# A change to a kernel

A Trainium2 kernel in raw Bass. Each change is traced through the code before it is run; then its result is given, and at the end why.

## The inputs

From the reference program:

~~~python
D_MODEL = 1024
BATCH = 1
SEQ = 256
DEPTH = 2
GRID_W = 64
HEAD_DIM = 64
ROPE_THETA = 10000.0
PLE_DIM = 256
NORM_EPS = 1e-6
NEG_INF = -1e30
Q_BLOCK = 128
A_HEADS = 4
A_Q_RANK = 256
A_KV_RANK = 128
A_NOPE = 64
A_ROPE = 32
A_V = 64
B_HEADS = 4
B_KV_HEADS = 2
C_PATTERNS = ((128, 1), (512, 4), (2048, 16))
C_HEADS_PER_GROUP = 4
C_BLOCK = 64
D_HEADS = 4
D_KV_HEADS = 2
D_HALF_WINDOW = 128
D_BLOCK = 128
N_BRANCHES = 4
BRANCH_WIDTH = 256
A_COLS = A_Q_RANK + A_KV_RANK + A_ROPE
B_COLS = (B_HEADS + 2 * B_KV_HEADS) * HEAD_DIM
C_COLS = len(C_PATTERNS) * 3 * C_HEADS_PER_GROUP * HEAD_DIM
D_COLS = (D_HEADS + 2 * D_KV_HEADS) * HEAD_DIM
GATE_COLS = N_BRANCHES * D_MODEL
IN_COLS = A_COLS + B_COLS + C_COLS + D_COLS + GATE_COLS
SPLIT_POINTS = (A_COLS, A_COLS + B_COLS, A_COLS + B_COLS + C_COLS, A_COLS + B_COLS + C_COLS + D_COLS)
D_FF = 4096
N_EXPERTS = 8
TOP_K = 2
MOE_FF = 3584
MOE_BLOCK = 128
N_DENSE = (DEPTH + 1) // 2
N_MOE = DEPTH // 2
def setup_inputs(seed: int = 0) -> dict:
    key = jax.random.key(seed)
    ks = iter(jax.random.split(key, 32))
    f32 = jnp.float32
    def w(shape, fan_in):
        return jax.random.normal(next(ks), shape, f32) * (fan_in ** -0.5)
    def gain(shape):
        return 1.0 + 0.05 * jax.random.normal(next(ks), shape, f32)
    return {
        "x": jax.random.normal(next(ks), (BATCH, SEQ, D_MODEL), f32),
        "p": jax.random.normal(next(ks), (DEPTH, BATCH, SEQ, PLE_DIM), f32),
        "w_in": w((DEPTH, D_MODEL, IN_COLS), D_MODEL),
        "a_qa_g": gain((DEPTH, A_Q_RANK)),
        "a_kva_g": gain((DEPTH, A_KV_RANK)),
        "a_w_uq": w((DEPTH, A_Q_RANK, A_HEADS * (A_NOPE + A_ROPE)), A_Q_RANK),
        "a_w_ukv": w((DEPTH, A_KV_RANK, A_HEADS * (A_NOPE + A_V)), A_KV_RANK),
        "b_q_g": gain((DEPTH, HEAD_DIM)),
        "b_k_g": gain((DEPTH, HEAD_DIM)),
        "d_sink": 0.5 * jax.random.normal(next(ks), (DEPTH, D_HEADS), f32),
        "w_branch": w((DEPTH, N_BRANCHES, BRANCH_WIDTH, D_MODEL), BRANCH_WIDTH),
        "w_out": w((DEPTH, D_MODEL, D_MODEL), D_MODEL),
        "mix_pre_g": gain((DEPTH, D_MODEL)),
        "mix_post_g": gain((DEPTH, D_MODEL)),
        "ffn_pre_g": gain((DEPTH, D_MODEL)),
        "ffn_post_g": gain((DEPTH, D_MODEL)),
        "ffn_w_gate": w((N_DENSE, D_MODEL, D_FF), D_MODEL),
        "ffn_w_up": w((N_DENSE, D_MODEL, D_FF), D_MODEL),
        "ffn_w_down": w((N_DENSE, D_FF, D_MODEL), D_FF),
        "router_w": w((N_MOE, D_MODEL, N_EXPERTS), D_MODEL),
        "router_b": 0.01 * jax.random.normal(next(ks), (N_MOE, N_EXPERTS), f32),
        "moe_w_gate": w((N_MOE, N_EXPERTS, D_MODEL, MOE_FF), D_MODEL),
        "moe_w_up": w((N_MOE, N_EXPERTS, D_MODEL, MOE_FF), D_MODEL),
        "moe_w_down": w((N_MOE, N_EXPERTS, MOE_FF, D_MODEL), MOE_FF),
        "ple_w_proj": w((DEPTH, PLE_DIM, D_MODEL), PLE_DIM),
        "ple_w_gate": w((DEPTH, D_MODEL, D_MODEL), D_MODEL),
        "ple_post_g": gain((DEPTH, D_MODEL)),
    }
def setup_inputs(seed=0):
    import zlib
    import numpy as np
    out = dict(_drawn_inputs(seed))
    spreads = {}
    factors = {'d_sink': 3.395, 'router_b': 8.0}
    for name, (base, spread) in spreads.items():
        noise = np.random.default_rng([zlib.crc32(name.encode()), seed]).standard_normal(out[name].shape)
        drawn = base * np.exp(spread * noise) if base else spread * noise
        out[name] = __import__('jax').numpy.asarray(drawn.astype(out[name].dtype))
    for name, factor in factors.items():
        out[name] = (out[name] * factor).astype(out[name].dtype)
    return out
~~~

## The kernel

This version passes the check below. Parts that the changes do not touch are left out, as marked.

~~~python
from contextlib import ExitStack
import numpy as np
import concourse.bass as bass
from concourse import mybir
ALU = mybir.AluOpType
ACT = mybir.ActivationFunctionType
AX = mybir.AxisListType
F32 = mybir.dt.float32
F32R = mybir.dt.float32r
I32 = mybir.dt.int32
P = 128
D_MODEL, SEQ, DEPTH = 1024, 256, 2
NT = SEQ // P
NK = D_MODEL // P
# ... lines 15 to 29 left out
RING = 6
SLOT = 2048
WORK = 26432
# ... lines 33 to 62 left out
        half = dim // 2
# ... lines 64 to 74 left out
WIDE_Z = [(B0, 512), (A0, B0 - A0), (D0, 512), (C0, 512)]
NARROW_Z = [(c, 256) for c in range(C0 + 512, D0, 256)]
def mixer_steps():
    zn = [("z", s) for s in NARROW_Z]
    steps = [("z", WIDE_Z[0]), ("norm_b",)] + [("z", s) for s in WIDE_Z[1:3]] + [("square_a",), ("z", WIDE_Z[3])]
# ... lines 80 to 86 left out
    for j, (b, h) in enumerate(heads):
# ... lines 88 to 103 left out
        if b == "C" and not last_of_branch:
            steps += [("more", j + 1) + heads[j + 1]]
        if item:
            steps += [("swap", item)]
        if last_of_branch and j + 1 < len(heads):
            steps += [("score", j + 1) + heads[j + 1]]
    steps += [("fill", u) for u in range(fill, 32)]
    return steps
# ... lines 112 to 127 left out
def pv_places():
    after = {}
    for n, s in enumerate(MIXER):
# ... lines 131 to 133 left out
        after[n] = n
        if follows[0] in ("swap", "more", "score"):
# ... lines 136 to 154 left out
def statistics():
# ... lines 156 to 162 left out
    return {k: n for n, k in enumerate(order)}
STAT = statistics()
def exchange_uses():
# ... lines 166 to 171 left out
    for layer in range(DEPTH):
# ... lines 173 to 192 left out
        if layer % 2:
            for t in range(NT):
# ... lines 195 to 197 left out
                if t == 0:
                    add(layer, "proj", 0, 0)
                    add(layer, "proj", 0, 1)
            add(layer, "rank")
        else:
            for t, half in ((0, 0), (0, 1), (1, 0), (1, 1)):
                add(layer, "proj", t, half)
    return {u: n for n, u in enumerate(uses)}, beside_units
def exchange_banks():
    last, bank_of, prior = {0: None, 1: None, 2: None}, [], []
    before_units = {}
    for (layer, *name), n in USE.items():
# ... lines 210 to 212 left out
        bank = UP if name == ["proj", 1, 1] else min(allowed, key=lambda b: -1 if last[b] is None else last[b])
# ... lines 214 to 225 left out
    def __init__(self, sem, at=0):
        self.sem, self.at = sem, at
# ... lines 228 to 236 left out
        return X_COUNT(DEPTH - 1, 1, 0) + 2 * t + half
    return X_COUNT(DEPTH - 1, 1, 0) + 2 * NT + (t and 1 + half)
HALF_SQUARES = {(0, "ple", 1): 0, (DEPTH - 1, "fpost", 0): 1, (DEPTH - 1, "ple", 1): 2}
HALVES = [slice(0, 512), slice(512, 1024)]
def PARAMS(layer):
    return 16 * (11 * (layer + 1) + 3)
def wait_from(eng, sem, value):
    if not isinstance(value, int) or value > 0:
        eng.wait_ge(sem, value)
# ... lines 246 to 251 stand in the diff
        self.down_done, self.first_tile_done = sem("ff_down_done"), sem("ff_down_first_tile_done")
class ExpertPass:
    def __init__(self, sem, tag, slots, loads0):
        self.slots, self.loads0 = slots, loads0
        self.first_row = 0 if tag == "moe" else N_EXPERTS
        self.up_gate_hi, self.up_gate_split = sem(f"{tag}_up_gate_hi_ready"), sem(f"{tag}_up_gate_split")
        self.up_gate_used = sem(f"{tag}_up_gate_used")
        self.down_hi, self.down_split = sem(f"{tag}_down_hi_ready"), sem(f"{tag}_down_split")
        self.silu_ready = sem(f"{tag}_silu_ready")
        self.hidden_ready, self.turned = sem(f"{tag}_hidden_ready"), sem(f"{tag}_hidden_turned")
# ... lines 262 to 278 left out
def ring_plan():
    plan, at, loops = {}, 0, {}
    for layer in range(DEPTH):
        for s in MIXER:
# ... lines 283 to 286 left out
            if s[0] == "fill" and s[1] % 8 == 0:
                b = BRANCH_ID[BRANCH_ORDER[s[1] // 8]]
                for i in range(4):
                    plan[at] = (layer, "gate", b, i)
# ... lines 291 to 305 left out
FF_BLOCKS = 2 * CW // P
# ... lines 307 to 310 left out
def trunk(nc, args):
# ... lines 312 to 316 left out
    with ctx:
# ... lines 318 to 325 left out
        def sem(name):
            return ctx.enter_context(nc.semaphore(name))
# ... lines 328 to 333 left out
        hT = sb("hT", [P, NK, SEQ])
        work_at = place[0]
        work = sb("work", [P, WORK])
        def rounded(name, at, shape):
            return nc.alloc_sbuf_tensor_at(name, shape, F32R, offset=work_at + 4 * at)
# ... lines 339 to 346 left out
        rtr_w = sb("rtr_w", [P, NK, 8])
# ... lines 348 to 364 left out
        def carve(start=0):
            at = [start]
            def take(n):
                at[0] += n
                assert at[0] <= WORK
                return work[:, at[0] - n:at[0]]
# ... lines 371 to 379 left out
        take(NK * SEQ)
        oT = take(NK * SEQ)
        post_tmp = oT.rearrange("p (t d) -> p t d", t=NT)
        oT = oT.rearrange("p (b s) -> p b s", b=NK)
# ... lines 384 to 392 left out
        zT_hi = nc.alloc_sbuf_tensor_at("zT_hi", [P, NK, SEQ], F32R, offset=hT_at)
        zT_lo = rounded("zT_lo", 13376, [P, NK, SEQ])
        z_hi_w = rounded("z_hi_w", 15424, [P, 2, SLOT])
        on_qa, on_heads, on_kc = [rounded(f"narrow_hi{at}", at, [P, NK, CW]) for at in (7488, 16448, 19520)]
        NARROW_HI = [on_qa, on_kc, on_heads, on_kc, on_heads, on_kc, on_heads]
        gate_hi_low = rounded("gate_hi_low", 12096, [P, 2, 512])[:, :, :]
        gate_hi_b = rounded("gate_hi_b", 0, [P, NT, GATE0])[:, :, B0:C0]
        late_gate_hi = rounded("late_gate_hi", 1024, [P, 3, 2, 512])
        up_gate_hi_w = rounded("up_gate_hi_w", 0, [P, 4, SLOT])
        ple_tmp = work[:, 2048:4096].rearrange("p (t d) -> p t d", t=NT)
        weight_hi_w = rounded("weight_hi_w", 5120, [P, 4, SLOT])
        junk = work[:, 4096:4096 + D_MODEL]
        down_hi_w = rounded("down_hi_w", 8192, [P, 2, SLOT])
        down_lo_w = rounded("down_lo_w", 12288, [P, 2, SLOT])
        hidden_hi = rounded("hidden_hi", 16384, [P, 4, SEQ])
        hidden_lo = rounded("hidden_lo", 17408, [P, 4, SEQ])
        first_gate_lo = nc.alloc_sbuf_tensor_at("first_gate_lo", [P, SLOT], F32R, offset=cn_at + 4 * CONST_AT["mask"])
        take = carve(18432)
        hidden = take(2 * SEQ)
        silu = take(4 * SEQ)
# ... lines 413 to 421 stand in the diff
        back_sb = work[:, 13312:17408].rearrange("p (t n d) -> p t n d", t=NT, n=2)
        take = carve(25088)
        p_sb = take(NT * PLE_DIM).rearrange("p (t c) -> p t c", t=NT)
        pleT = take(2 * SEQ).rearrange("p (k s) -> p k s", k=2)
        halved = hT[:, :, :].rearrange("p k s -> p (k s)").rearrange("p (t d) -> p t d", t=NT)
        halved_1 = work[:, 25088:26112]
        first_part = p_sb.rearrange("p t c -> p (t c)")
        second_part = work[:, 19456:19968]
        ple_hi_0 = rounded("ple_hi_0", 0, [P, SLOT])
        fsum, second_rows = xn, work[:, 23040:25088].rearrange("p (t d) -> p t d", t=NT)
        last_y_hi, last_y_lo = rounded("last_y_hi", 25088, [P, D_MODEL]), rounded("last_y_lo", 22016, [P, D_MODEL])
        last_spread = rounded("last_spread", 18432 + 6 * SEQ, [P, SEQ])
        proj_w = work[:, 13376:15424].rearrange("p (k c) -> p k c", k=2)
# ... lines 435 to 451 left out
        ps = ctx.enter_context(nc.psum_tensor("ps", [P, 8, 512], F32))
        O_BANK = ps[:, 3, 0:SEQ].rearrange("p (h s) -> p h s", h=2)
        def acc(t):
            return ps[:, 4 + 2 * t:6 + 2 * t, :]
        GATE_BANK, TURN_BANK, UP_BANK, SPREAD_BANK = (ps[:, b, :] for b in range(4))
        BACK = [ps[:, 2:4, :], ps[:, 6:8, :]]
        GATHER = [ps[:, 6, :], ps[:, 7, :]]
# ... lines 459 to 485 left out
        half_ple_done, half_gate, half_prod, half_rows = [sem(f"second_tile_first_half_{n}") for n in ("ple", "gate", "product", "rows")]
# ... lines 487 to 506 left out
        ffn = FeedForward(sem)
# ... lines 508 to 513 left out
        def expert_lo(run, b, j):
            if run is main_pass and isinstance(b, int) and (b, j) == (0, 0):
# ... lines 516 to 519 left out
        def turn_banks(layer, kind, t):
            return ps[:, 0:2, :] if (layer, kind, t) == (DEPTH - 1, "xt", 0) else acc(t)
        def product_parts(parts, weights):
            return list(enumerate(((parts[0], weights[0]), (parts[0], weights[1]), (parts[1], weights[0]))))
# ... lines 524 to 533 left out
        def stream_slot(layer, n):
# ... lines 535 to 537 left out
            return WHERE[(layer, "gate", BRANCH_ID[BRANCH_ORDER[order]], c // 2)], c % 2
        def stream_part(slot, n, pair):
            if n < len(NARROW_Z):
                return slot.rearrange("p (k c) -> p k c", k=NK)[:, :, pair]
# ... lines 542 to 552 left out
        def released(pos):
# ... lines 554 to 557 left out
            if kind == "gate":
# ... lines 559 to 567 left out
        def _(sp):
            w_in_v = [w_in[l].rearrange("(k p) c -> p k c", p=P) for l in range(DEPTH)]
            def load(pos, after_over=False):
# ... lines 571 to 594 left out
                if prior >= 0:
# ... lines 596 to 601 left out
                    elif kind == "ple":
                        n = r[0]
                        if n == 2:
                            sp.wait_ge(ffn.down_split, 2 * FF_BODIES - 1)
                        else:
                            sp.wait_ge(ffn.gu_ready, N_FFN_BLOCKS - (2 if n < 2 else 0))
# ... lines 608 to 613 left out
            def loop_ended(run):
                if run is ffn:
                    sp.wait_ge(ffn.gu_ready, N_FFN_BLOCKS)
                    sp.wait_ge(ffn.down_split, 2 * FF_BODIES)
# ... lines 618 to 620 left out
            def ffn_loads(body):
                for i in range(2):
                    for j in range(3):
# ... lines 624 to 628 left out
                        elif j < 2:
                            sp.wait_ge(ffn.gu_ready, (body - 1) * FF_BLOCKS + 2 * (i + 1))
                        else:
                            sp.wait_ge(ffn.down_split, (body - 1) * 2 + i + 1)
# ... lines 633 to 688 left out
            for layer in range(DEPTH):
# ... lines 690 to 703 left out
                else:
                    all_expert_loads(main_pass)
                    sp.wait_ge(overflow_ready, 1)
                    more = sp.value_load(overflow[0:1, 0:1], min_val=0, max_val=1)
# ... lines 708 to 722 left out
        def _(pool):
# ... lines 724 to 778 left out
            for layer in range(DEPTH):
# ... lines 780 to 809 left out
                if layer % 2:
# ... lines 811 to 824 left out
                    more = pool.value_load(overflow[0:1, 0:1], min_val=0, max_val=1)
# ... lines 826 to 841 left out
        def _(pe):
            mm = nc.tensor.matmul
# ... lines 844 to 848 left out
            def emptied(layer, *name):
                pe.wait_ge(ex_done, USE[(layer,) + name] + 1)
# ... lines 851 to 857 left out
            def wide_product(layer, bank, i, half, t):
# ... lines 859 to 861 left out
                hi, lo = [a.rearrange("p (k c) -> p k c", k=4) for a in (z_hi_w[:, half, :], ring_lo[:, pos % RING, :])]
                for k in range(4):
                    for n, (a, b) in product_parts((zT_hi, zT_lo), (hi, lo)):
                        m = mm(bank[:, 0:w], a[:, 4 * half + k, t * P:(t + 1) * P], b[:, k, 0:w],
# ... lines 866 to 882 left out
            def split_product(layer, kind, i, t, halves=range(2)):
                pos = WHERE[(layer, kind, i)]
                pe.wait_ge(weight_split, weight_number(layer, kind, i) + 1)
                hi, lo = [w.rearrange("p (k c) -> p k c", k=2) for w in (weight_place(layer, kind, i), ring_lo[:, pos % RING, :])]
                for k in range(2):
                    for n, (a, w) in enumerate(((hT_hi, hi), (hT_hi, lo), (hT_lo, hi))):
                        for half in halves:
                            m = mm(acc(t)[:, half, :], a[:, 2 * i + k, t * P:(t + 1) * P], w[:, k, half * 512:(half + 1) * 512],
                                   start=(i == k == n == 0), stop=(i == 3 and k == 1 and n == 2))
                return m
            def gate_part(layer, u, t):
# ... lines 894 to 896 left out
                hi, lo = gate_hi(u), stream_lo(layer, len(NARROW_Z) + u)
                for k in range(2):
                    for n, (a, w) in product_parts((zT_hi, zT_lo), (hi, lo)):
                        m = mm(ps[:, 6 + t, :], a[:, 2 * kp + k, t * P:(t + 1) * P], w[:, k, :],
                               start=(kp == k == n == 0), stop=(kp == GROUP - 1 and k == 1 and n == 2))
                return m
            def up_part(layer, group, t):
# ... lines 904 to 914 left out
                bank = ps[:, 3 if last else UP, :]
                for k in range(2):
                    m = mm(bank, oT[:, 2 * branch + k, t * P:(t + 1) * P], wb[:, k, blk * 512:(blk + 1) * 512],
# ... lines 918 to 926 left out
            def swap(layer, item):
# ... lines 928 to 943 left out
                for u, g in enumerate(groups):
                    bank = bank_for(layer, "swap", item, u)
                    for i, b in enumerate(g):
# ... lines 947 to 961 left out
            def score(layer, j, b, h, g):
                n = SETS * layer + SET0[j] + g
                wait_from(pe, score_read, n)
                for i in range(1 + g):
                    for t in range(NT):
                        q, k = score_operands(b, h, g + i, t)
                        to = ps[:, 4 + t, i * P:(i + 1) * P] if g else ps[:, 4 + t, 0:SEQ]
                        m = mm(to, q, k, start=True, stop=True)
# ... lines 970 to 976 left out
            def head_values(layer, j, b, h):
# ... lines 978 to 980 left out
                for g in range(NSETS[b]):
                    emptied(layer, "turn", j, g)
                    n = SETS * layer + SET0[j] + g
                    for i in range(2):
                        for t in range(NT):
                            v = values(b, h, 0, i) if g == 0 else values(b, h, 1 + i, t)
                            m = mm(O_BANK[t * HD:(t + 1) * HD, h % 2, :], v, pT[:, n % NPT, i, t * P:(t + 1) * P],
                                   start=(g == i == 0), stop=(g == NSETS[b] - 1 and i == 1))
                    m.then_inc(pv_done, 1)
# ... lines 990 to 1006 stand in the diff
                    if j in (0, 2):
                        pe.wait_ge(ffn.down_split, 2 * body + j // 2 + 1)
                    jj = j % 4
                    down_product(acc, tiles, jj, first, last).then_inc(done, 1)
                if more == "end":
                    gate_up(0)
                    down(-1)
                    for j in range(FF_BLOCKS - 1):
                        gate_up(j + 1)
                        down(j, tiles=(0,), done=ffn.first_tile_done)
                    down(FF_BLOCKS - 1, tiles=(0,), done=ffn.first_tile_done, last=True)
# ... lines 1018 to 1024 left out
                if more is not None:
                    down(-1)
                gate_up(1)
                down(0, first=more is None)
# ... lines 1029 to 1032 left out
            def down_product(to, tiles, j, first, last):
                hi, lo = [w[:, j // 2, :].rearrange("p (k c) -> p k c", k=2) for w in (down_hi_w, down_lo_w)]
                for t in tiles:
                    for n, (a, w) in enumerate(((hidden_hi, hi), (hidden_hi, lo), (hidden_lo, hi))):
                        for half in range(2):
                            m = mm(to(t)[:, half, :], a[:, j, t * P:(t + 1) * P],
                                   w[:, j % 2, half * 512:(half + 1) * 512], start=first and n == 0, stop=last and n == 2)
                return m
            def turn_tokens(run, e):
                pe.wait_ge(run.rows_in, 16 * (e if run is main_pass else e + 1))
# ... lines 1043 to 1047 left out
            def gather_first(run):
                pe.wait_ge(first_picked, 1)
                pe.wait_ge(xn_done, 2 * NT * DEPTH)
                for half in range(2):
                    for i in range(4):
                        c = (4 * half + i) * P
                        for t in range(NT):
                            m = mm(GATHER[half][:, i * P:(i + 1) * P], xn[:, t, c:c + P], pick[:, t, :],
                                   start=(t == 0), stop=(t == NT - 1))
                    m.then_inc(run.gathered, 1)
            def expert_turn(run, b):
                pe.wait_ge(run.hidden_ready, b + 1)
# ... lines 1060 to 1071 left out
            def expert_chunk(run):
                def chunk(b, e, c):
                    no_chunk_before = isinstance(b, int) and b == 0
                    no_expert_before = isinstance(e, int)
                    def product(bank, j):
# ... lines 1077 to 1080 left out
                        hi = up_gate_hi_w[:, j, :].rearrange("p (k c) -> p k c", k=4)
                        lo = expert_lo(run, b, j).rearrange("p (k c) -> p k c", k=4)
                        for k in range(4):
                            for n, (xs, w) in enumerate(((tokens_hi, hi), (tokens_hi, lo), (tokens_lo, hi))):
                                m = mm(bank, xs[:, 4 * half + k, :], w[:, k, :], start=(half == k == n == 0),
                                       stop=(half == 1 and k == 3 and n == 2))
                        m.then_inc(run.up_gate_used, 1)
                    wait_from(pe, run.silu_ready, b)
# ... lines 1089 to 1101 left out
                    wait_from(pe, run.hidden_ready, b)
# ... lines 1103 to 1105 left out
            def experts(run):
                if run is main_pass:
# ... lines 1108 to 1111 left out
            def last_down(run):
                last = ALL_CHUNKS - 1
                expert_turn(run, last)
                if run is main_pass:
# ... lines 1116 to 1118 left out
            def down_by_halves(run, b):
                pe.wait_ge(run.turned_split, b + 1)
                for half in range(2):
                    for j in range(E_BLOCKS):
                        if half == 0 and j % 2 == 0:
                            pe.wait_ge(run.down_split, 2 * b + j // 2 + 1)
                        hi, lo = [w[:, j // 2, :].rearrange("p (k c) -> p k c", k=2) for w in (down_hi_w, down_lo_w)]
                        for n, (a, w) in enumerate(((hidden_hi, hi), (hidden_hi, lo), (hidden_lo, hi))):
                            m = mm(acc(0)[:, half, :], a[:, j, 0:P], w[:, j % 2, half * 512:(half + 1) * 512],
# ... lines 1128 to 1134 left out
            def spread_last():
                pe.wait_ge(last_spread_ready, 1)
                for half in range(2):
                    pe.wait_ge(last_split, half + 1)
                    for t in range(NT):
                        for n, y in enumerate((last_y_hi, last_y_lo)):
                            m = mm(BACK[t][:, half, :], last_spread[:, t * P:(t + 1) * P], y[:, half * 512:(half + 1) * 512],
# ... lines 1142 to 1187 left out
            for layer in range(DEPTH):
                if layer == 0:
                    turn_split_tile(layer, "pre", xn, 0)
                for step_number, s in enumerate(MIXER):
                    if s[0] == "z":
                        c, w = s[1]
                        if s[1] in WIDE_Z:
                            i = WIDE_Z.index(s[1])
                            banks = [bank_for(layer, "z", c, t) for t in range(NT)]
                            if i == 0:
# ... lines 1198 to 1202 left out
                                wide_product(layer, banks[0], i, 1, 0).then_inc(ex_ready, 1)
# ... lines 1204 to 1214 left out
                        else:
# ... lines 1216 to 1218 left out
                            hi, lo = NARROW_HI[n], stream_lo(layer, n)
# ... lines 1220 to 1228 left out
                    elif s[0] == "project_a":
                        emptied(layer, "swap", "An", 1)
                        pe.wait_ge(params_in, PARAMS(layer))
                        for t in range(NT):
# ... lines 1233 to 1237 left out
                            mm(bank, lowT[:, 2, t * P:(t + 1) * P], w_ukv[:, :], start=True, stop=True).then_inc(ex_ready, 1)
# ... lines 1239 to 1330 left out
                else:
                    pe.wait_ge(routed, 1)
                    bank = bank_for(layer, "rank")
                    mm(bank[:, 0:8], upper, chosen[:, 0, :], start=True, stop=True)
                    mm(bank[:, 8:16], ones, chosen[:, 0, :], start=True, stop=False)
                    mm(bank[:, 8:16], upper, chosen[:, 1, :], start=False, stop=True)
                    mm(bank[:, 16:24], ones, chosen[:, 0, :], start=True, stop=False)
                    mm(bank[:, 16:24], ones, chosen[:, 1, :], start=False, stop=True).then_inc(ex_ready, 1)
                    experts(main_pass)
                    pe.wait_ge(overflow_ready, 1)
                    more = pe.value_load(overflow[0:1, 0:1], min_val=0, max_val=1)
                    with pe.If(more <= 0):
# ... lines 1343 to 1357 left out
        def _(act):
            copy, activation = nc.scalar.copy, nc.scalar.activation
            def taken(layer, *name):
                n = USE[(layer,) + name]
                act.wait_ge(ex_ready, n + 1)
                return ps[:, BANK_OF[n], :]
# ... lines 1364 to 1371 left out
            def turned_tile(layer, kind, t):
                for b in range(2):
                    bank = taken(layer, kind, t, b).rearrange("p (i s) -> p i s", i=4)
                    copy(hT[:, 4 * b:4 * b + 4, t * P:(t + 1) * P], bank).then_inc(ex_done, 1)
            def tile_his(layer, kind, t):
                to = zT_hi if kind == "pre" else hT_hi
                for b in range(2):
                    act.wait_ge(tile_turned, tile_number(layer, kind, t, b) + 1)
                    copy(to[:, 4 * b:4 * b + 4, t * P:(t + 1) * P], turn_banks(layer, kind, t)[:, b, :].rearrange("p (i s) -> p i s", i=4))\
# ... lines 1381 to 1386 left out
            def merged_his(layer, blk, t):
                bank = taken(layer, "merged", blk, t).rearrange("p (i s) -> p i s", i=4)
                activation(hT_hi[:, 4 * blk:4 * blk + 4, t * P:(t + 1) * P], bank, ACT.Copy, scale=0.5).then_inc(merged_hi, 1)
            def gate_tanh(layer, group, t):
# ... lines 1391 to 1397 left out
                activation(egate[:, t, :], ps[:, 6 + t, :], ACT.Tanh, scale=half_rstd[:, layer, t:t + 1]).then_inc(egate_done, 1)
# ... lines 1399 to 1402 left out
            def z_his(layer, i, half):
# ... lines 1404 to 1411 left out
                copy(wide(z_hi_w[:, half, :]), wide(slot_of(pos))).then_inc(z_hi, 1)
            def stream_his(layer, n):
# ... lines 1414 to 1427 left out
                if u < 0:
                    copy(NARROW_HI[n][:, :, :], stream_full(layer, n)).then_inc(stream_hi, 1)
                else:
                    copy(gate_hi(u), stream_full(layer, n)).then_inc(stream_hi, 1)
            def weight_his(layer, kind, i):
                pos = WHERE[(layer, kind, i)]
                loaded(act, pos)
                copy(weight_place(layer, kind, i), slot_of(pos)).then_inc(weight_hi, 1)
            def swapped(layer, item):
                if item in ("Aq", "Ak"):
                    for u in range(2):
                        bank = taken(layer, "swap", item, u)
                        dst = qaT if item == "Aq" else kaT
                        copy(dst[0:A_QK, 2 * u:2 * u + 2, :], bank[0:A_QK, :].rearrange("p (h s) -> p h s", h=2)).then_inc(ex_done, 1)
                elif item == "An":
                    for u, (a, n) in enumerate(((0, 2), (2, 1))):
                        bank = taken(layer, "swap", item, u)
                        copy(lowT[:, a:a + n, :], bank[:, 0:n * SEQ].rearrange("p (h s) -> p h s", h=n)).then_inc(ex_done, 1)
                elif item[-1] == "q":
                    to = qT if item[0] in "BD" else qcT[:, 2 * int(item[1]):2 * int(item[1]) + 2, :]
                    bank = taken(layer, "swap", item, 0)
                    copy(to[:, :, :], bank.rearrange("p (h s) -> p h s", h=2)).then_inc(ex_done, 1)
                else:
# ... lines 1451 to 1454 left out
                    ins = copy(to[:, a:a + n, :], keys)
                    if a == 0:
                        for half in range(2):
                            r, other = slice(half * HD, (half + 1) * HD), slice((1 - half) * HD, (2 - half) * HD)
                            ins = copy(to[r, n:2 * n, :], keys[other])
                    ins.then_inc(ex_done, 1)
            def up_gate_his(i, body):
                for n in range(2):
                    j = 3 * i + n
                    act.wait_ge(slot_in[ring_slot(j)], ((LOOPS[0] + j) // RING + 1 + body) * 16)
                    copy(up_gate_hi_w[:, 2 * i + n, :], ring[:, ring_slot(j), :]).then_inc(ffn.up_gate_hi, 1)
            def silus(body, last=False):
                block0 = body * FF_BLOCKS
                for j in range(FF_BLOCKS):
                    if j % 2 == 0:
                        n = 3 * (j // 2) + 2
                        act.wait_ge(slot_in[ring_slot(n)], ((LOOPS[0] + n) // RING + 1 + body) * 16)
# ... lines 1472 to 1479 stand in the diff
                        up_gate_his(0, body + 1)
            def expert_his(run, b, j):
                slot = expert_slot(j)
                act.wait_ge(run.slots[slot], (run.loads0[j] + 1 + b) * 16)
                if run is main_pass and isinstance(b, int) and (b, j) == (1, 0):
                    act.wait_ge(run.up_gate_used, 1)
                if j < 4:
                    copy(up_gate_hi_w[:, j, :], ring[:, slot, :]).then_inc(run.up_gate_hi, 1)
                else:
                    wait_from(act, run.down_done, 2 * (b - 1) + j - 3)
                    copy(down_hi_w[:, j - 4, :], ring[:, slot, :]).then_inc(run.down_hi, 1)
            def expert_silu(run, b):
                act.wait_ge(run.up_gate_used, 4 * b + 2)
                wait_from(act, run.hidden_ready, b)
                activation(e_silu, GATE_BANK, ACT.Silu).then_inc(run.silu_ready, 1)
            def turned_his(run, b):
                act.wait_ge(run.turned, b + 1)
                copy(hidden_hi[:, :, 0:CAP], TURN_BANK.rearrange("p (j n) -> p j n", j=E_BLOCKS)).then_inc(run.turned_hi, 1)
            def tokens(run, b, e, half, first):
# ... lines 1499 to 1501 left out
                copy(tokens_hi[:, 4 * half:4 * half + 4, :], GATHER[half].rearrange("p (k n) -> p k n", k=4)).then_inc(run.tokens_hi, 1)
            def fetch_rows(run, e):
                act.dma_start(token_rows, by_expert[run.first_row + e]).then_inc(run.rows_in, 16)
            def keep_result(run, e):
                act.wait_ge(run.down_done, 2 * (e + 1) * E_CHUNKS)
                copy(y_sb, acc(0).rearrange("p b c -> p (b c)")).then_inc(run.y_ready, 1)
                act.wait_ge(run.y_ready, e + 1)
                act.dma_start(by_expert[run.first_row + e], y_sb).then_inc(run.y_stored, 16)
            def expert_chunk(run):
                def chunk(b, e, c):
                    no_chunk_before = isinstance(b, int) and b == 0
                    no_expert_before = isinstance(e, int)
                    split_before = no_chunk_before and run is main_pass
# ... lines 1515 to 1521 left out
                    if c == 2:
                        if no_expert_before and run is main_pass:
# ... lines 1524 to 1528 left out
                    down_split_before = run is main_pass and isinstance(b, int) and b == 1
# ... lines 1530 to 1553 left out
            def last_result_his(half):
                act.wait_ge(main_pass.down_done, 2 * ALL_CHUNKS - 1 + half)
                copy(last_y_hi[:, half * 512:(half + 1) * 512], acc(0)[:, half, :]).then_inc(last_hi, 1)
# ... lines 1557 to 1598 left out
            def plain_turned(layer):
                copy(pleT, taken(layer, "pt").rearrange("p (k s) -> p k s", k=2)).then_inc(ex_done, 1)
            def plain_part(layer, to, t, half):
                activation(to[:, t, half * 512:(half + 1) * 512], taken(layer, "proj", t, half), ACT.Copy, scale=0.5)                    .then_inc(ex_done, 1)
            for layer in range(DEPTH):
# ... lines 1604 to 1612 left out
                for s in MIXER:
# ... lines 1614 to 1637 left out
                    elif s[0] == "project_a":
                        for t in range(NT):
# ... lines 1640 to 1642 left out
                            copy(qa_sb[:, t, :], bank[:, 0:384]).then_inc(ex_done, 1)
                            bank = taken(layer, "kva", t)
                            copy(kva[:, t, :], bank).then_inc(ex_done, 1)
# ... lines 1646 to 1656 left out
                    elif s[0] == "turn":
                        _, j, b, h = s
                        for g in range(NSETS[b]):
# ... lines 1660 to 1662 left out
                            copy(pT[:, n % NPT, :, :], bank.rearrange("p (k s) -> p k s", k=NT)).then_inc(ex_done, 1)
# ... lines 1664 to 1702 left out
                for t in range(NT):
# ... lines 1704 to 1710 left out
                    if t == 1 and layer % 2:
                        logits_out()
                        activation(first_part, taken(layer, "proj", 0, 0), ACT.Copy, scale=0.5).then_inc(ex_done, 1)
# ... lines 1714 to 1718 left out
                if layer % 2:
                    activation(second_part, taken(layer, "proj", 0, 1), ACT.Copy, scale=0.5).then_inc(ex_done, 1)
                turned_input(layer, 1)
                if layer % 2 == 0:
# ... lines 1723 to 1728 left out
                    act.wait_ge(ffn.first_tile_done, FF_BLOCKS)
# ... lines 1730 to 1732 left out
                    act.wait_ge(ffn.down_done, N_FFN_BLOCKS)
                    square((layer, "fpost", 1), acc(1).rearrange("p b c -> p (b c)"), junk)
                    copy(halved_1, halved[:, 1, :]).then_inc(second_half_moved, 1)
                else:
# ... lines 1737 to 1741 left out
                    copy(rank, bank[:, 0:24].rearrange("p (t e) -> p t e", t=3)).then_inc(ex_done, 1)
                    expert_his(main_pass, 0, 3)
                    act.wait_ge(ex_done, USE[(1, "proj", 0, 1)] + 1)
# ... lines 1745 to 1750 left out
                    more = act.value_load(overflow[0:1, 0:1], min_val=0, max_val=1)
                    with act.If(more <= 0):
# ... lines 1753 to 1756 left out
                        copy(last_spread[:, :], SPREAD_BANK[:, 0:SEQ]).then_inc(last_spread_ready, 1)
# ... lines 1758 to 1770 left out
                    with act.Else():
# ... lines 1772 to 1777 left out
                        copy(last_spread[:, :], SPREAD_BANK[:, 0:SEQ]).then_inc(last_spread_ready, 1)
# ... lines 1779 to 1800 left out
        def _(dve):
# ... lines 1802 to 1839 left out
            def tile_los(layer, kind, t):
                hi, lo = (zT_hi, zT_lo) if kind == "pre" else (hT_hi, hT_lo)
# ... lines 1842 to 1887 left out
            def rotate(src, dst, table, t, heads, groups):
# ... lines 1889 to 1900 left out
                if dst is None:
# ... lines 1902 to 1968 left out
            def softmax(layer, j, b, h):
# ... lines 1970 to 1974 left out
                for g in range(NSETS[b]):
                    k = SETS * layer + SET0[j] + g
                    dve.wait_ge(scored, k + 1)
                    for t in range(NT):
                        s = ps[:, 4 + t, 0:SEQ]
# ... lines 1980 to 1986 left out
                    if b == "C" and g == 0 and odd_unit_before(j, b) is not None:
# ... lines 1988 to 1998 left out
                if b != "C" and odd_unit_before(j, b) is not None:
# ... lines 2000 to 2008 left out
            def up_gate_los(i, body):
                for n in range(2):
                    slot = ring_slot(3 * i + n)
                    dve.wait_ge(ffn.up_gate_hi, 4 * body + 2 * i + n + 1)
                    v.tensor_tensor(ring_lo[:, slot, :], ring[:, slot, :], up_gate_hi_w[:, 2 * i + n, :], ALU.subtract)\
                        .then_inc(ffn.up_gate_split, 1)
            def hiddens(body, last=False):
                block0 = body * FF_BLOCKS
                for j in range(FF_BLOCKS):
                    if j % 2 == 0:
                        dve.wait_ge(ffn.down_hi, body * 2 + j // 2 + 1)
# ... lines 2020 to 2034 stand in the diff
                    if j == 2 and not last:
                        up_gate_los(0, body + 1)
            def expert_los(run, b, j):
                slot = expert_slot(j)
                if j < 4:
                    dve.wait_ge(run.up_gate_hi, 4 * b + j + 1)
                    v.tensor_tensor(expert_lo(run, b, j), ring[:, slot, :], up_gate_hi_w[:, j, :], ALU.subtract)\
                        .then_inc(run.up_gate_split, 1)
                else:
# ... lines 2044 to 2047 left out
            def expert_hidden(run, b):
                dve.wait_ge(run.silu_ready, b + 1)
                dve.wait_ge(run.up_gate_used, 4 * b + 4)
                wait_from(dve, run.turned, b)
                v.tensor_tensor(e_hidden, e_silu, UP_BANK, ALU.mult).then_inc(run.hidden_ready, 1)
            def turned_los(run, b):
                dve.wait_ge(run.turned_hi, b + 1)
                v.tensor_tensor(hidden_lo[:, :, 0:CAP], TURN_BANK.rearrange("p (j n) -> p j n", j=E_BLOCKS),
                                hidden_hi[:, :, 0:CAP], ALU.subtract).then_inc(run.turned_split, 1)
# ... lines 2057 to 2065 left out
            def find_rows():
# ... lines 2067 to 2069 left out
                for n, onehot in enumerate((first, second)):
# ... lines 2071 to 2073 left out
            def last_pick():
# ... lines 2075 to 2080 left out
                for n, onehot in enumerate((first, second)):
# ... lines 2082 to 2153 left out
            def last_ple_ends(layer):
                g = 5 * layer + 4
                dve.wait_ge(gain_in[g % 2], 16 * (g // 2 + 1))
                for t, halves in ((0, (slice(0, D_MODEL),)), (1, HALVES)):
                    for i, part in enumerate(halves):
# ... lines 2159 to 2170 left out
            def expert_chunk(run):
                def chunk(b, e, c):
                    no_chunk_before = isinstance(b, int) and b == 0
                    no_expert_before = isinstance(e, int)
                    split_before = no_chunk_before and run is main_pass
# ... lines 2176 to 2254 left out
            for layer in range(DEPTH):
# ... lines 2256 to 2321 left out
                for t in range(NT):
                    dve.wait_ge(mix_done, NT * layer + t + 1)
                    if t == 1 and layer % 2 == 0:
                        n = USE[(layer, "pt")]
                        dve.wait_ge(ex_ready, n + 1)
                        v.tensor_copy(pleT, ps[:, BANK_OF[n], :].rearrange("p (k s) -> p k s", k=2)).then_inc(ex_done, 1)
                    residual(layer, "post", 1, t, flat(t), post_tmp[:, t, :])
                    if t == 1 and layer % 2 == 0:
# ... lines 2330 to 2332 left out
                        v.tensor_scalar(halved[:, 0, 0:512], ps[:, BANK_OF[n], :], 0.5, None, ALU.mult).then_inc(ex_done, 1)
# ... lines 2334 to 2337 left out
                if layer % 2 == 0:
                    tile_los(layer, "fpre", 1)
                    dve.wait_ge(ex_ready, USE[(layer, "proj", 1, 1)] + 1)
# ... lines 2341 to 2345 left out
                    dve.wait_ge(ffn.first_tile_done, FF_BLOCKS)
# ... lines 2347 to 2349 left out
                    dve.wait_ge(ffn.down_done, N_FFN_BLOCKS)
                    residual(layer, "fpost", 3, 1, flat(1), post_tmp[:, 1, :])
                else:
# ... lines 2353 to 2356 left out
                    more = dve.value_load(overflow[0:1, 0:1], min_val=0, max_val=1)
                    steps = step.at
# ... lines 2359 to 2434 left out
~~~

## The check

Each version is built for the chip and then run in the instruction-level simulator with its race detector on. The run must end, and the outputs must be finite and agree with the reference within bounds. A version can fail by a data race, a semaphore race, a deadlock, NaN or inf, wrong values, a read of memory that it has not written, or a refusal by the build. The simulator fills memory that was never written with NaN and refuses most reads of bytes that still belong to an earlier tile. The race detector takes semaphore waits and drains, with what follows from them, as order. Queue order serves between TensorE's matmuls and transposes, except in the row-tile case below; on another engine it does not order a compute instruction's write after an earlier compute instruction's read, whatever the distance. It also counts as data races, when nothing orders them, two engines on one PSUM bank and 32-partition quadrant, reads included; two matmuls from different row tiles of one tiling mode into one bank and quadrant; and two Pool instructions in which different Q7 cores both read or both write the same 16 partitions, the cores being counted from each operand's start partition. A wait on an engine's compute instruction covers its earlier compute instructions. Most reads of SBUF or PSUM bytes last written under another tensor's name are refused, padding included.

## Change 1, to the kernel above

~~~diff
--- before.py
+++ after.py
@@ -246,6 +246,7 @@
 class FeedForward:
     def __init__(self, sem):
         self.gu_ready, self.silu_ready = sem("ff_gate_up_ready"), sem("ff_silu_ready")
+        self.low_copied, self.gate_summed = sem("ff_low_part_copied"), sem("ff_gate_parts_summed")
         self.hidden_step, self.hidden_ready = sem("ff_hidden_step"), sem("ff_hidden_ready")
         self.up_gate_hi, self.up_gate_split = sem("ff_up_gate_hi_ready"), sem("ff_up_gate_split")
         self.down_hi, self.down_split = sem("ff_down_hi_ready"), sem("ff_down_split")
@@ -413,9 +414,11 @@
         e_hidden, e_silu = hidden[:, 0:ECW], silu[:, 0:ECW]
         hidden = hidden.rearrange("p (n s) -> p n s", n=2)
         silu = silu.rearrange("p (n s) -> p n s", n=4)
+        gate_up_sum = work[:, 18432:18432 + 4 * SEQ].rearrange("p (n i s) -> p n i s", n=2, i=2)
         small_at = 18432 + 7 * SEQ
         hT_hi = rounded("hT_hi", 20992, [P, NK, SEQ])
         hT_lo = rounded("hT_lo", 23040, [P, NK, SEQ])
+        hT_both = rounded("hT_both", 20992, [P, 2, NK, SEQ])
         tokens_hi = rounded("tokens_hi", 20992, [P, NK, CAP])
         tokens_lo = rounded("tokens_lo", 22016, [P, NK, CAP])
         y_sb, token_rows = work[:, 23040:24064], work[:, 24064:25088]
@@ -990,17 +993,20 @@
             def feed_forward(body, more=None):
                 block0 = body * FF_BLOCKS
                 def gate_up(j):
-                    wait_from(pe, ffn.hidden_ready, block0 + j - 3)
+                    wait_from(pe, ffn.hidden_ready, block0 + j - 1)
                     if j % 2 == 0:
                         pe.wait_ge(ffn.up_gate_split, body * 4 + j + 2)
                     cols = slice((j % 2) * P, (j % 2 + 1) * P)
                     for i in range(2):
                         hi = up_gate_hi_w[:, 2 * (j // 2) + i, :].rearrange("p (k c) -> p k c", k=NK)
                         lo = ring_lo[:, ring_slot(3 * (j // 2) + i), :].rearrange("p (k c) -> p k c", k=NK)
+                        both = ps[:, 2 * (j % 2) + i, :].rearrange("p (n s) -> p n s", n=2)
                         for k in range(NK):
-                            for n, (w, xs) in enumerate(((hi, hT_hi), (hi, hT_lo), (lo, hT_hi))):
-                                m = mm(ps[:, j, i * SEQ:(i + 1) * SEQ], w[:, k, cols], xs[:, k, :],
-                                       start=(k == 0 and n == 0), stop=(k == NK - 1 and n == 2))
+                            if k == NK - 1:
+                                mm(both[:, 0, :], lo[:, k, cols], hT_hi[:, k, :], start=False, stop=False)
+                            m = mm(both, hi[:, k, cols], hT_both[:, :, k, :], start=(k == 0), stop=(k == NK - 1))
+                            if k < NK - 1:
+                                mm(both[:, 0, :], lo[:, k, cols], hT_hi[:, k, :], start=False, stop=False)
                     m.then_inc(ffn.gu_ready, 1)
                 def down(j, first=False, last=False, tiles=range(NT), done=ffn.down_done):
                     pe.wait_ge(ffn.hidden_ready, block0 + j + 1)
@@ -1472,8 +1478,12 @@
                         wait_from(act, ffn.down_done, block0 + j - 2)
                         copy(down_hi_w[:, j // 2, :], ring[:, ring_slot(n), :]).then_inc(ffn.down_hi, 1)
                     act.wait_ge(ffn.gu_ready, block0 + j + 1)
-                    wait_from(act, ffn.hidden_ready, block0 + j - 3)
-                    activation(silu[:, j, :], ps[:, j, SEQ:2 * SEQ], ACT.Silu).then_inc(ffn.silu_ready, 1)
+                    wait_from(act, ffn.hidden_ready, block0 + j - 1)
+                    banks = 2 * (j % 2)
+                    copy(gate_up_sum[:, j % 2, :, :], ps[:, banks:banks + 2, SEQ:2 * SEQ]).then_inc(ffn.low_copied, 1)
+                    gate = gate_up_sum[:, j % 2, 1, :]
+                    act.wait_ge(ffn.gate_summed, block0 + j + 1)
+                    activation(gate, gate, ACT.Silu).then_inc(ffn.silu_ready, 1)
                     if j == 0:
                         up_gate_his(1, body)
                     if j == 2 and not last:
@@ -2020,15 +2030,19 @@
                         wait_from(dve, ffn.down_done, block0 + j - 2)
                         v.tensor_tensor(down_lo_w[:, j // 2, :], ring[:, ring_slot(3 * (j // 2) + 2), :], down_hi_w[:, j // 2, :],
                                         ALU.subtract).then_inc(ffn.down_split, 1)
-                    h, hi, lo = hidden[:, j % 2, :], hidden_hi[:, j, :], hidden_lo[:, j, :]
+                    h, gate = gate_up_sum[:, j % 2, 0, :], gate_up_sum[:, j % 2, 1, :]
+                    hi, lo = hidden_hi[:, j, :], hidden_lo[:, j, :]
+                    banks, steps = 2 * (j % 2), block0 * 3 + 3 * j
+                    dve.wait_ge(ffn.low_copied, block0 + j + 1)
+                    v.tensor_tensor(gate, ps[:, banks + 1, 0:SEQ], gate, ALU.add).then_inc(ffn.gate_summed, 1)
+                    v.tensor_tensor(h, ps[:, banks, 0:SEQ], h, ALU.add).then_inc(ffn.hidden_step, 1)
                     dve.wait_ge(ffn.silu_ready, block0 + j + 1)
+                    dve.wait_ge(ffn.hidden_step, steps + 1)
+                    v.tensor_tensor(h, gate, h, ALU.mult).then_inc(ffn.hidden_step, 1)
                     wait_from(dve, ffn.down_done, block0 + j - 3)
-                    wait_from(dve, ffn.hidden_ready, block0 + j)
-                    v.tensor_tensor(h, silu[:, j, :], ps[:, j, 0:SEQ], ALU.mult).then_inc(ffn.hidden_step, 1)
-                    steps = block0 * 2 + 2 * j
-                    dve.wait_ge(ffn.hidden_step, steps + 1)
+                    dve.wait_ge(ffn.hidden_step, steps + 2)
                     v.tensor_copy(hi, h).then_inc(ffn.hidden_step, 1)
-                    dve.wait_ge(ffn.hidden_step, steps + 2)
+                    dve.wait_ge(ffn.hidden_step, steps + 3)
                     v.tensor_tensor(lo, h, hi, ALU.subtract).then_inc(ffn.hidden_ready, 1)
                     if j == 0:
                         up_gate_los(1, body)
~~~

### Trace

1. The diff, in order.
 - `FeedForward`: new semaphores `low_copied` and `gate_summed`.
 - Buffers: `gate_up_sum` is a view of `work` at 18432, 1024 words, shaped [n, i, s]. `hT_both` is a new F32R tensor at 20992, [P, 2, 8, 256], over `hT_hi` and `hT_lo`.
 - `gate_up`: block j moves from PSUM bank j to banks 2*(j%2)+i. The two matmuls on `hi` become one of 512 columns with moving operand `hT_both`. The `hidden_ready` wait goes from j-3 to j-1.
 - `silus`: an ACT copy of both low halves, a wait on `gate_summed`, then Silu in place.
 - `hiddens`: two DVE adds, then the product. `hidden_step` rises by 3 a block instead of 2, and the `hidden_ready` wait at block0+j is gone.

2. Space and shape. `hT_hi` holds 8*256 = 2048 words, 20992 to 23040, and `hT_lo` holds 23040 to 25088. `hT_both` covers 20992 to 25088, so its index 0 is exactly `hT_hi` and index 1 `hT_lo`. The slice `hT_both[:, :, k, :]` is [128, 2, 256]: 512 moving columns, one 2 KiB bank of output. The Trainium skill's PSUM page allows up to 512 fp32 columns in one bank, so the shape is legal.

3. Accumulation for i=0, j=0. At k=0 the wide matmul has `start=True` and covers all of bank 0. The `lo` matmul then adds to columns 0 to 255 with `start=False`. At k=7 the `lo` matmul comes before the wide one, which carries `stop`. Columns 0 to 255 hold hi*hi + lo*hi and columns 256 to 511 hold hi*lo. Their sum is the old three-product result, and each bank has one starting matmul.

4. Sum and roles. Formerly i=1 was the Silu operand (`ps[:, j, SEQ:2 * SEQ]`). Now `gate = gate_up_sum[:, j % 2, 1, :]` comes from bank banks+1, which is i=1, and `h` from bank banks. The product is silu(gate) * h, as before.

5. Do ACT and DVE meet on a bank? ACT copies both banks and raises `low_copied` to block0+j+1. DVE waits for that value before either add. ACT then waits for `gate_summed` and works only in SBUF on `gate`. PE reuses the pair at block j+2 after `wait_from(pe, ffn.hidden_ready, block0 + j + 1)`, which means block j is finished. For j=2 in body 0 that is 1; for j=0 in body 1 it is 3, with block 2 the last owner of banks 0 and 1. Steady-state reuse is ordered.

6. SBUF slots of `gate_up_sum`. ACT's copy for block j waits for `hidden_ready` block0+j-1, so block j-2, the last user of slot j%2, has made its `lo`. This covers what the removed DVE wait covered for `h`. DVE's gate add writes after the copy through `low_copied`; Silu follows `gate_summed`; the product waits for `silu_ready`.

7. `hidden_step` counts. With `steps = block0 * 3 + 3 * j`, body 0 block 0 waits for 1, 2, 3 and raises it at the h add, product and hi copy. Block 1 starts from 3 and waits 4, 5, 6; body 1 block 0 starts from 12. The counts agree. `hidden_hi` is still written after `down_done` at block0+j-3.

8. Could it deadlock? PE runs gate_up(0), down(-1), gate_up(1), down(0), gate_up(2), and so on. gate_up(2) in body 0 needs `hidden_ready` 1, which needs gu_ready 1, the copy, the adds, Silu, the product and `down_split` 1, none of which waits on gate_up(2). It also needs `up_gate_split` 4, made by `up_gate_his(1, body)` and `up_gate_los(1, body)` in block 0. DVE's adds need nothing from later PE work. No cycle appears in the printed lines.

9. First use of banks 1 to 3 in body 0. Formerly gate_up(0) wrote bank 0, gate_up(1) bank 1 and gate_up(2) bank 2. Now gate_up(0) writes 0 and 1, and gate_up(1) writes 2 and 3. In body 0, gate_up(1) has a `hidden_ready` target of 0, which `wait_from` skips, and no wait of its own on `up_gate_split`; only gate_up(0)'s wait for 2 stands before it.

10. Who used bank 2 just before? `bank = UP if name == ["proj", 1, 1]` puts the last projection of layer 0 in UP, and `UP_BANK` is bank 2. ACT reads it in `plain_part`; DVE only waits for it to be written, with `dve.wait_ge(ex_ready, USE[(layer, "proj", 1, 1)] + 1)` after `tile_los(layer, "fpre", 1)`. The old gate_up(2) waited for `up_gate_split` 4, made by DVE in `hiddens` after that read. The new gate_up(1) lacks that wait. Whether `up_gate_los(0, 0)` precedes or follows the projection read lies in left-out lines, as do waits before the first body. A race is possible here but not settled by the printed code.

11. Who writes the bytes of `hT_both`, and under which name? The upper half comes from `tile_his`: `to = zT_hi if kind == "pre" else hT_hi`, then `copy(to[...], ...)`. The lower half comes from `tile_los`, with `hi, lo = ... (hT_hi, hT_lo)`. The diff adds no write to `hT_both`; its only use is `mm(both, hi[:, k, cols], hT_both[:, :, k, :], ...)`.

12. Is `hT_both` merely a view of one tensor? `rounded` calls `nc.alloc_sbuf_tensor_at(name, shape, F32R, ...)`, so "hT_both" is a separate named tensor at the same offset, unlike `gate_up_sum`, a slice of `work`. The check refuses most reads of bytes last written under another tensor's name. In gate_up(0), i=0, k=0, the moving operand is 512 words per partition: 256 last written as "hT_hi" and 256 as "hT_lo". None was written as "hT_both". The refusal applies on every schedule.

13. The same test on the other new operands. `gate_up_sum` is written and read as `work`. The `lo` matmuls read `hT_hi` under its own name, and `both` is a slice of `ps`. Only `hT_both` breaks the naming rule.

14. Ranking. The arithmetic, counts and steady-state bank rotation hold. The possible bank 2 race arises at gate_up(1) and depends on unseen lines. The foreign-name read arises earlier, at the very first feed-forward matmul, and depends on no timing. The forecast is a refused read of `hT_both`.

Verdict before the run: it reads memory that it has not written, or goes out of bounds (chance of passing: 17 in 100).

### Result

The version read memory that it had not written, or went out of bounds.

~~~text
RuntimeError: Attempt to read data for sbuf tensor hT_both_99 (id: 56) accessed memory that's potentially conflicting with
  - hT_hi_97 (line 339, 
~~~

## Trying a fix

Step 12 found this fault: the message refuses a read for sbuf tensor hT_both_99 (id: 56) over hT_hi_97 (line 339), and is cut there. All three names need one allocation. Step 10's bank 2 order, lost from gate_up(1), is restored too.

~~~diff
--- before.py
+++ after.py
@@ -417,7 +417,6 @@
         gate_up_sum = work[:, 18432:18432 + 4 * SEQ].rearrange("p (n i s) -> p n i s", n=2, i=2)
         small_at = 18432 + 7 * SEQ
-        hT_hi = rounded("hT_hi", 20992, [P, NK, SEQ])
-        hT_lo = rounded("hT_lo", 23040, [P, NK, SEQ])
         hT_both = rounded("hT_both", 20992, [P, 2, NK, SEQ])
+        hT_hi, hT_lo = hT_both[:, 0, :, :], hT_both[:, 1, :, :]
         tokens_hi = rounded("tokens_hi", 20992, [P, NK, CAP])
         tokens_lo = rounded("tokens_lo", 22016, [P, NK, CAP])
@@ -1031,4 +1030,6 @@
                 if more is not None:
                     down(-1)
+                if more is None:
+                    emptied(0, "proj", 1, 1)
                 gate_up(1)
                 down(0, first=more is None)
~~~

Writes through hT_hi and hT_lo now belong to hT_both at the same addresses, so the wide operand reads its own tensor. The added wait puts the first use of bank 2 after the last projection's read; that read likely needs nothing from the feed-forward pass, so no deadlock is expected. Left-out uses of the two names may need a tensor handle instead of a slice, and another fault may have been hidden. A pass is more likely than not. Chance of passing: 77 in 100.

The patched version passed the check.

The run confirms that one allocation clears the refused read (the patched version was not run on a chip). That hunk quiets the name check: addresses and values stay the same. The added wait was not tested alone, so neither the bank 2 race nor its cure is proven. That the read needs nothing from the feed-forward pass was a guess at left-out lines. The wait could also stand inside `gate_up`.

## Why change 1 failed

The deciding rule is the stated check: most reads of bytes last written under another tensor's name are refused, this matmul operand's among them. Before the change each matmul in `gate_up` read `hT_hi` or `hT_lo` under the name its writer used.

`rounded` fixes each address by `offset`, so a chip would read the same bytes, and only the checker objects to this fault. The repair of the names satisfies the checker rather than curing wrong data.

The trace in hindsight. The forecast was right, by the real cause. Step 12 decided it, with step 11's list of writers.

Step 8 has a slip: "PE runs gate_up(0), down(-1), gate_up(1)" for body 0. The code guards it with `if more is not None:`, so a call with the default `more` skips `down(-1)`; the no-cycle finding stands.

Step 10's bank 2 doubt rested on left-out lines, and neither result settles it. The failing version stopped at the refused read, and the patched version has `emptied(0, "proj", 1, 1)` before `gate_up(1)`, so no run reached that gap without a wait over it.

To carry over. When a change lays one wider tensor over two existing ones so that a single matmul can read both, check that the writers use the new tensor or views of it. When the same change moves a loop's early trips to other PSUM banks, check which wait covered those banks' previous reader.
